# Gated feed-forward halves around recurrent and attention mixing for 264 tokens

A Trainium2 kernel in Tile, and a series of changes to it. Each change is traced through the code, then its result is given.

The kernel carries 256 prompt tokens and 8 decode tokens through a half-step feed-forward layer, a mixing layer with a chunked recurrence and attention, a second feed-forward layer and a final normalisation. `gemm` streams weight chunks in over `SP`, `A` and `V` split each into a high and a low part, and `TE` sums three products per 128-column slice of a chunk in a bank of PSUM. In the mixing layer the tasks are Python generators, and `tick`, called between weight chunks, resumes each task once, so that a step between two `yield`s is issued as one piece. The small matmuls of these tasks share the `NM = 5` slots of the tag `m`. Tile derives the waits between engines and the release of slots from the order in which the code issues the accesses.

## The inputs

The reference program's inputs, by name, type and shape:

~~~text
x_prompt: float32 [1, 256, 2048]
x_sample: float32 [8, 1, 2048]
cache_k: float32 [1, 8, 128, 4, 64]
cache_v: float32 [1, 8, 128, 4, 64]
state_wkv: float32 [1, 8, 16, 64, 64]
state_shift: float32 [1, 8, 3328]
rel_bias: float32 [32, 16]
ffn1_norm: float32 [1, 2048]
ffn1_w_gate: float32 [1, 2048, 5504]
ffn1_w_up: float32 [1, 2048, 5504]
ffn1_w_down: float32 [1, 5504, 2048]
mix_norm: float32 [1, 2048]
w_in: float32 [1, 2048, 4864]
attn_sinks: float32 [1, 16]
shift_mu: float32 [1, 3328]
decay_w0: float32 [1, 1024]
decay_w2: float32 [1, 64, 1024]
aaa_a0: float32 [1, 1024]
aaa_a2: float32 [1, 64, 1024]
gate_g2: float32 [1, 128, 1024]
key_k: float32 [1, 1024]
key_a: float32 [1, 1024]
bonus_r_k: float32 [1, 16, 64]
ln_x_w: float32 [1, 1024]
ln_x_b: float32 [1, 1024]
w_out: float32 [1, 2048, 2048]
ffn2_norm: float32 [1, 2048]
ffn2_w_gate: float32 [1, 2048, 5504]
ffn2_w_up: float32 [1, 2048, 5504]
ffn2_w_down: float32 [1, 5504, 2048]
final_norm: float32 [2048]
~~~

## The kernel

This version passes the check below. Parts that the changes do not touch are left out, as marked.

~~~python
import math
from contextlib import ExitStack, nullcontext
import numpy as np
import concourse.bass as bass
import concourse.tile as tile
from concourse import mybir
F32 = mybir.dt.float32
F32R = mybir.dt.float32r
AF = mybir.ActivationFunctionType
ALU = mybir.AluOpType
AX = mybir.AxisListType
P = 128
NP = 256
NB = 8
T = NP + NB
D = 2048
KD = 16
FF = 5504
NF = 43
NPAIR = 8
NSH = 26
NIN = 38
HALF = (slice(0, 64), slice(64, 128))
PARTS = [8, 7, 7, 7, 7, 7]
BATCH = [2, 2, 2, 2]
CH, NRAW, NHL = 4, 6, 4
NACC, NM = 3, 5
NH, NQ, NT, NLD = 16, 8, 16, 6
ROW = 320
NWARM = 11
NGM, NKR, NUV, NTT, NBT = 10, 5, 3, 2, 5
NSTEP = 4
DWAIT = (11, 11, 11, 3)
PW = (2, 1, 3, 2, 9)
ALPHA = math.exp(-0.5)
LKV = 26
SEQ = [('b', 0), ('b', 1), ('b', 2), ('b', 3), ('kv', 0), ('kv', 1), ('kv', 2), ('kv', 3), ('q', 0), ('q', 1), ('q', 2), ('q', 3), ('q', 4), ('q', 5), ('q', 6), ('q', 7)]
PASS = [[0,1,2,3],[4,5,6,7],[8,9,10,11,12,13,14,15]]
VG1, VGM, VG2, VGF = 0, 16, 32, 48
VMU, VKK, VKA, VA0, VRK, VLW, VLB, VSK, VSD = 64, 90, 98, 106, 114, 122, 130, 138, 154
NVEC = 155
CID, CBO, CCM, CMK = 0, 128, 256, 384
def body(tc, I, O):
    nc = tc.nc
    V, A, G, TE, SP = nc.vector, nc.scalar, nc.gpsimd, nc.tensor, nc.sync
    cnt = [0]
    big = [None]
    def uid(s):
        cnt[0] += 1
        return f"{s}{cnt[0]}"
    def tt(e, out, a, b, op):
        return e.tensor_tensor(out=out, in0=a, in1=b, op=op)
    def stt(out, a, s, b, op0, op1):
        return V.scalar_tensor_tensor(out=out, in0=a, scalar=s, in1=b, op0=op0, op1=op1)
    def ts(e, out, a, s1, op0, s2=None, op1=None):
        k = {} if op1 is None else dict(op1=op1)
        e.tensor_scalar(out=out, in0=a, scalar1=s1, scalar2=s2, op0=op0, **k)
    def act(out, in_, f, **k):
        return A.activation(out=out, in_=in_, func=f, **k)
    def bc(ap, shape):
        return ap.broadcast_to(list(shape))
    def mm(out, lhsT, rhs, start=True, stop=True, **k):
        return TE.matmul(out, lhsT, rhs, start=start, stop=stop, **k)
    def behind(i):
        tc.add_manual_dep(i.ins, big[0].ins.name, mybir.DependencyInfo(mybir.DependencyClass.NoSync, mybir.DependencyReason.SCHED_ONLY))
        return i
    tasks = []
    def tick(hold=()):
        for g in list(tasks):
            if g not in hold and next(g, tasks) is tasks:
                tasks.remove(g)
    def drain(only, hold=()):
        while any(g in only for g in tasks):
            tick(hold)
    def spawn(g):
        tasks.append(g)
        return g
    def pause(n):
        for _ in range(n):
            yield
    with ExitStack() as ctx:
        cp = ctx.enter_context(tc.tile_pool(name="cp", bufs=1))
        sp = ctx.enter_context(tc.tile_pool(name="sp", bufs=1))
        wp = ctx.enter_context(tc.tile_pool(name="wp", bufs=1))
        pp = ctx.enter_context(tc.tile_pool(name="pp", bufs=1, space=bass.MemoryType.PSUM))
        dp = ctx.enter_context(tc.tile_pool(name="dp", bufs=1, space=bass.MemoryType.DRAM))
        cur = [None]
        def blk(tag, n, dt=F32):
            t = sp.tile([P, n * ROW + (16 if tag == "y" else 0)], dt, tag=tag, bufs=1, name=uid(tag))
            return [t[:, j * ROW:j * ROW + T] for j in range(n)]
        def pairs(*rows):
            return [(t[j], t[j - 1]) for t in rows for j in range(len(t) - 1, 0, -2)]
        def tmp(shape=(P, T), dt=F32):
            pool, n = cur[0]
            return pool.tile(list(shape), dt, tag="t", bufs=n, name=uid("t"))
        def acc():
            return pp.tile([P, 512], F32, tag="acc", bufs=NACC, name=uid("acc"))
        def mp():
            return pp.tile([P, 512], F32, tag="m", bufs=NM, name=uid("m"))
        def chunk(src, n, e, ahead=True):
            w = n * P
            with tc.high_priority() if ahead else nullcontext():
                raw = wp.tile([P, CH * P], F32, tag="raw", bufs=NRAW, name=uid("raw"))
                hi = wp.tile([P, CH * P], F32R, tag="hi", bufs=NHL, name=uid("hi"))
                lo = wp.tile([P, CH * P], F32R, tag="lo", bufs=NHL, name=uid("lo"))
                SP.dma_start(raw[:, :w], src)
                A.copy(hi[:, :w], raw[:, :w])
                tt(e, lo[:, :w], raw[:, :w], hi[:, :w].bitcast(F32), ALU.subtract)
            return hi, lo
        def gemm(ps, src, xs, step=None, rng=None, ahead=True, ready=None):
            n = len(xs)
            for k0 in range(0, n, CH):
                k1 = min(n, k0 + CH)
                if rng and k0 not in rng:
                    continue
                hi, lo = ready or chunk(src[:, k0 * P:k1 * P], k1 - k0, V, ahead)
                for k in range(k0, k1):
                    xh, xl = xs[k]
                    c = slice((k - k0) * P, (k - k0 + 1) * P)
                    mm(ps[:, :T], hi[:, c], xh, k == 0, False)
                    mm(ps[:, :T], hi[:, c], xl, False, False)
                    big[0] = mm(ps[:, :T], lo[:, c], xh, False, k == n - 1)
                if step:
                    step()
        vec = cp.tile([P, NVEC], F32, name="vec")
        C = cp.tile([P, 512], F32, name="C")
        ss = cp.tile([P, NSH, NB], F32, name="ss")
        ones = cp.tile([P, P], F32, name="ones")
        G.memset(ones, 1.0)
        eps = cp.tile([P, 2], F32, name="eps")
        G.memset(eps[:, 0:1], 1e-5)
        G.memset(eps[:, 1:2], 64e-5)
        act(eps[:, 0:1], eps[:, 0:1], AF.Copy)
        warm = mp()
        for _ in range(NWARM):
            mm(warm[:, :P], ones, ones)
        def vc(i):
            return vec[:, i:i + 1]
        class Norm:
            def __init__(self, col, to=None, sq=None, most=2, gains=None):
                self.gains = vec[:, col:col + KD] if gains is None else gains
                self.most, self.xs, self.sums = most, [], [[], []]
                self.to, self.sq, self.free = to, sq, []
            def split(self, x, pin=False):
                k = len(self.xs)
                g = self.gains[:, k:k + 1]
                hi, lo = self.to[k]
                keep = tc.keep_in_program_order if pin else lambda i: i
                ins = keep(act(hi, x, AF.Copy, scale=g))
                keep(stt(lo, x, g, hi.bitcast(F32), ALU.mult, ALU.subtract))
                self.xs.append((hi, lo))
                return ins
            def square(self, x, e=0, pin=False):
                if not (self.sums[0] or self.sums[1] or self.free):
                    self.free = list(self.sq)
# ... lines 156 to 167 left out
            def rstd(self, r):
                ps = mp()
                p = self.sums[0] + self.sums[1]
                for i, q in enumerate(p):
                    mm(ps[:, :T], ones, q, i == 0, i == len(p) - 1)
                act(r, ps[:, :T], AF.Sqrt, scale=1.0 / D, bias=eps[:, 0:1])
                V.reciprocal(r, r)
                return r
        def early(pi):
            keep = tc.keep_in_program_order
            if pi == 1:
                keep(A.dma_start(vec, I["vec"]))
                keep(A.dma_start(C, I["cst"]))
                keep(A.dma_start(ss, I["shs"]))
        copies = [(n, c, b) for n, c in (("ks", "ck"), ("vs", "cv")) for b in range(NB)]
        def copy_one():
            n, c, b = copies.pop()
            tc.keep_in_program_order(A.dma_start(O[n][b, 0:127, :], I[c][b, 1:128, :]))
        def hblock(nf):
            h = cur[0][0].tile([P, max(PARTS), 2, ROW], F32R, tag="h", bufs=2, name=uid("h"))
            return [(h[:, k, 1, :T], h[:, k, 0, :T]) for k in reversed(range(nf))]
        def ffn(nrm, xr, gu, dn, nxt, load, begin=None, side=None, ready=None):
            rstd = None
            f0 = 0
            for pi, nf in enumerate(PARTS):
                hs = hblock(nf)
                late = []
                if begin:
                    early(pi)
                first = pi == 0
                if first:
                    banks = [acc() for _ in range(NACC)] + [mp() for _ in range(NM)]
# ... lines 200 to 202 left out
                    for k0 in range(0, KD, CH):
# ... lines 204 to 206 left out
                        for i, ps in enumerate(banks):
                            with tc.issue_after(at.ins) if begin and k0 == 0 < i else nullcontext():
                                gemm(ps, gu[i // 2, i % 2], xs, rng=(k0,), ahead=False, ready=ready)
                            ready = None
# ... lines 211 to 217 left out
                for f in range(f0 + n0 if first else f0, f0 + nf):
# ... lines 219 to 221 left out
                        def step():
                            for k in [x for _, x in zip(range(2), sq)]:
                                nrm.square(xr[k], k % 2, True)
# ... lines 225 to 239 left out
                    for j, pg, pu in now:
                        E = V if last else G
                        g = tmp()
                        tt(V, g, pg, rstd, ALU.mult)
                        s = tmp()
                        act(s, g, AF.Silu)
                        u = tmp()
                        tt(V, u, pu, rstd, ALU.mult)
                        tt(E, u, u, s, ALU.mult)
                        hi, lo = hs[j - f0]
                        A.copy(hi, u)
                        tt(E, lo, u, hi.bitcast(F32), ALU.subtract)
                if pi == len(PARTS) - 1:
                    nrm.xs = None
                for o in range(KD):
                    ps = acc()
                    gemm(ps, dn[o, :, f0 * P:(f0 + nf) * P], hs)
                    stt(xr[o], ps[:, :T], 0.5, xr[o], ALU.mult, ALU.add)
                    if pi == len(PARTS) - 1:
                        nxt(o)
                f0 += nf
        def first_ffn(n2):
            def load(k0):
                return n1.split(xr[k0], True)
            def nxt(o):
                n2.split(xr[o])
                n2.square(xr[o])
                A.dma_start(xsp[o], xr[o])
            with tc.tile_pool(name="f1", bufs=1) as fp:
                cur[0] = (fp, NH)
                x0 = fp.tile([P, KD + T], F32, name="x0")
                A.dma_start(x0, I["x0"])
                n1 = Norm(VG1, pairs(*xs4), ob, gains=x0[:, 0:KD])
                xr = [x0[:, KD:]]
                at = load(0)
                with tc.issue_after(at.ins):
                    first = chunk(I["gu1"][0, 0][:, 0:CH * P], CH, V, False)
                for e, j0, j1 in ((A, 1, 2), (SP, 2, 4)):
                    xg = fp.tile([P, j1 - j0, T], F32, name=uid("x"))
                    e.dma_start(xg, I["xT"][:, j0:j1, :])
                    xr += [xg[:, j] for j in range(j1 - j0)]
                def more(q):
                    xg = fp.tile([P, 4, T], F32, tag="x", bufs=3, name=uid("x"))
                    tc.keep_in_program_order(A.dma_start(xg, I["xT"][:, q * 4:q * 4 + 4, :]))
                    xr.extend(xg[:, j] for j in range(4))
                ffn(n1, xr, I["gu1"], I["dn1"], nxt, load, more, None, first)
        def dec_state(fp, XR):
# ... lines 287 to 289 left out
            def bj(i):
                return bc(XR[:, i:i + 1, :], shp)
            for k in range(64 // n):
                r = slice(k * n, k * n + n)
                S, t1, t2 = (fp.tile(list(shp), F32, tag="sd", bufs=9, name=uid("sd")) for _ in range(3))
# ... lines 295 to 303 left out
        def mixing(n2, n3, XD, XR):
            with tc.tile_pool(name="mx", bufs=1) as mx:
                cur[0] = (mx, NT)
                return mixing_body(mx, n2, n3, XD, XR)
        def mixing_body(mx, n2, n3, XD, XR):
            def fix(shape, name):
                return mx.tile(list(shape), F32, name=name)
            def ring(shape, tag, bufs):
                return mx.tile(list(shape), F32, tag=tag, bufs=bufs, name=uid(tag))
            def load(src, shape):
                t = ring(shape, "ld", NLD)
                SP.dma_start(t, src)
                return t
# ... lines 317 to 326 left out
            PJ = [fix((P, 268), f"pj{i}") for i in range(3)]
# ... lines 328 to 342 left out
            scr = [dp.tile([BATCH[b] * 16, 1024], F32, tag=f"sa{b}", name=f"sa{b}") for b in range(nbat)]
            mixed = [None] * 16
            have = [False]
            def win(t):
                ps = acc()
                gemm(ps, I["win"][t], n2.xs, tick)
                if not have[0]:
                    n2.rstd(rs)
                    have[0] = True
                return ps
            def shifted(t, d):
                ps = win(t)
                pj = PJ[t % 3]
                with tc.high_priority():
                    tt(V, pj[:, 1:1 + T], ps[:, :T], rs, ALU.mult)
                G.tensor_copy(shc[:, t, :], pj[:, NP:NP + NB + 1])
                act(d[:, :NP], pj[:, 0:NP], AF.Copy, scale=vc(VMU + t))
                A.copy(d[:, NP:], ss[:, t, :])
                stt(d, pj[:, 1:1 + T], nmu[:, t:t + 1], d, ALU.mult, ALU.add)
                return d
            la, sgl = fix((P, T), "la"), fix((P, T), "sgl")
            class Batch:
                pass
            def c4(x):
                return x[:, :NP].rearrange("p (c t) -> p c t", c=4)
            def prep(p, bt, k, xrr, xk, xv):
                lw = load(I["lw"][p], (P, 256))
                zp = mp()
                mm(zp[:, :T], lw[0:65, 0:P], tw[0:65, :])
                ap = mp()
                mm(ap[:, :T], lw[:, P:2 * P], la)
                sg, a = tmp(), tmp()
                act(sg, zp[:, :T], AF.Tanh, scale=0.5)
                ts(G, sg, sg, 0.5, ALU.mult, 0.5, ALU.add)
                act(a, ap[:, :T], AF.Tanh, scale=0.5, bias=half[:, 8 + p:9 + p])
                kk, b = tmp(), tmp()
                act(kk, xk, AF.Copy, scale=vc(VKK + p))
                act(b, kk, AF.Square)
                yield from pause(PW[0])
                nps = mp()
                mm(nps[:, :T], bo, b)
# ... lines 384 to 400 left out
                BK, KR = ring((P, 4, 3, 64), "bk", 2), ring((P, 3, 4, 64), "kr", NKR)
# ... lines 402 to 451 left out
                for e in range(2):
                    for h in range(2):
                        A.copy(KR[HALF[h], 0, e:4:2, :],
                               kp[HALF[e], :256].rearrange("p (c t) -> p c t", c=2)[:, :, HALF[h]])
                bp = mp()
                for c in range(4):
                    TE.transpose(bp[:, c * P:(c + 1) * P], BK[:, c, 0:2, :], ident)
                bp = bp.rearrange("p (c t) -> p c t", c=4)
                BT = ring((P, 4, P), "BT", NBT)
                A.copy(BT[:, :, HALF[0]], bp[:, :, HALF[0]])
                for h in range(2):
                    A.copy(BT[HALF[h], :, HALF[1]], bp[HALF[1 - h], :, HALF[1]])
                bt.BT[k] = BT
                yield
                gv = mp()
                for c in range(4):
                    for h in range(2):
                        r, o = HALF[h], HALF[1 - h]
                        mm(gv[r, c * 64:c * 64 + 64], bt.Gm[k][h][o, c, 0:64], bt.UV[o, c, k, r])
                A.copy(KR[:, 2], gv[:, :256].rearrange("p (c t) -> p c t", c=4))
                dps = mp()
                for i in range(NB):
                    for h in range(2):
                        r = HALF[h]
                        mm(dps[r, 2 * i:2 * i + 2], st[i // 4][r, i % 4, :], XD[r, 6:8, p, i])
                dv = dps[:, 0:16].rearrange("p (b s) -> p s b", s=2)
                A.copy(XD[:, 0, p, :], dv[:, 0])
                tt(G, dq, dq, XD[:, 0:4:3, p, :], ALU.mult)
                tt(V, dq[:, 0], dv[:, 1], dq[:, 0], ALU.subtract)
                tt(G, XD[:, 7, p, :], dq[:, 0], dq[:, 1], ALU.add)
                yield
                bt.left -= 1
            def newbatch(i):
                bt = Batch()
                n = BATCH[i]
                bt.i, bt.n, bt.left, bt.p0, bt.near = i, n, n, sum(BATCH[:i]), 0
                bt.KR, bt.bv = [None] * n, [None] * n
                bt.Gm = [[None, None] for _ in range(n)]
                bt.BT = [None] * n
                bt.UV = ring((P, 4, n, P), "uv", NUV)
                return bt
            def chain(bt):
# ... lines 494 to 499 left out
                X = ring((ng * nr, 32, 32), "X", 1)
                Y = ring((ng * nr, nj, 32), "Xt", 1)
# ... lines 502 to 505 left out
                TT = ring((P, n * 4, 64), "TT", NTT)
# ... lines 507 to 509 left out
                for s in range(1, 31):
# ... lines 511 to 513 left out
                    keep = behind if s == 1 else lambda i: i
                    keep(tt(V, t, bc(X[:, s:s + 1, s + 1:], shp), bc(Y[:, :m, s:s + 1], shp), ALU.mult))
                    tt(V, Y[:, :m, s + 1:], Y[:, :m, s + 1:], t, ALU.add)
                    if s % NSTEP == 0:
                        yield
                YT = X[:, 0:nj, :]
                V.transpose(YT, Y)
                W, PT = ring((P, n, 3, 64), "W", 1), ring((P, n, 3, 64), "PT", 1)
                TN = PT.rearrange("p k c t -> p (k c t)")[:, :n * 128].rearrange("p (m t) -> p m t", t=32)
                tt(V, TN.rearrange("p m (j g) -> p m j g", g=ng), YT.rearrange("p j (m g) -> p m j g", g=ng),
                   bc(unit.rearrange("p (j g) -> p j g", g=ng).unsqueeze(1), (P, n * 4, nj, ng)), ALU.add)
                V.transpose(TT[:, :, 32:64], TN)
                for h in range(2):
                    x = h * 64
                    V.transpose(TT[x:x + 32, :, 0:32], TN[x:x + 32])
                yield from pause(7)
                ps = mp()
                for k in range(n):
                    for c in range(4):
                        for h in range(2):
                            j = k * 4 + c
                            mm(ps[h * 64 + 32:h * 64 + 64, j * 32:j * 32 + 32],
                               bt.Gm[k][h][h * 64:h * 64 + 32, c, 32:64], TN[h * 64:h * 64 + 32, j, :])
                zs = W.rearrange("p k c t -> p (k c t)")[:, :n * 128].rearrange("p (m t) -> p m t", t=32)
                for h in range(2):
                    r = slice(h * 64 + 32, h * 64 + 64)
                    A.copy(zs[r], ps[r, :n * P].rearrange("p (c t) -> p c t", t=32))
                yield
                ps = mp()
                for j in range(4 * n):
                    for h in range(2):
                        r = slice(h * 64 + 32, h * 64 + 64)
                        mm(ps[h * 64:h * 64 + 32, j * 32:j * 32 + 32], zs[r, j, :], TT[r, j, 32:64])
                for h in range(2):
                    r = slice(h * 64, h * 64 + 32)
                    A.copy(TT[r, :, 32:64], ps[r, :n * P].rearrange("p (c t) -> p c t", t=32))
                yield
                Ys = [yb[bt.p0 + k] for k in range(n)]
                uv = bt.UV
                N = ring((P, n, 4, 64), "N", 1)
                wus = [mp() for _ in range(n)]
                for k in range(n):
                    for c in range(4):
                        for h in range(2):
                            r = HALF[h]
                            mm(wus[k][r, c * P:c * P + P], TT[r, k * 4 + c, :], bt.KR[k][r, 0:3:2, c, :])
                for k in range(n):
                    v = wus[k].rearrange("p (c t) -> p c t", c=4)
                    (A.copy, V.tensor_copy)[k % 2](W[:, k], v[:, 1:4, 0:64])
                for k in range(n):
                    v = wus[k].rearrange("p (c t) -> p c t", c=4)
                    for h in range(2):
                        (V.tensor_copy, A.copy)[h](uv[HALF[h], :, k, HALF[h]], v[HALF[h], :, 64:128])
                yield
                pbs = [mp() for _ in range(n)]
                for k in range(n):
                    for c in range(1, 4):
                        x = (c - 1) * P
                        for h in range(2):
                            r = HALF[h]
                            mm(pbs[k][r, x:x + 64], W[r, k, c - 1, :], bt.BT[k][r, c, r])
                        for h in range(2):
                            r = HALF[h]
                            mm(pbs[k][r, x + 64:x + P], W[r, k, c - 1, :], bt.Gm[k][h][r, c, 64:128])
                for k in range(n):
                    v = pbs[k][:, :384].rearrange("p (c t) -> p c t", c=3)
                    A.copy(PT[:, k], v[:, :, 0:64])
                    tt(V, bt.KR[k][:, 1, 1:4, :], v[:, :, 64:128], bt.KR[k][:, 1, 1:4, :], ALU.add)
                pN, pY = mp(), mp()
                for k in range(n):
                    for c in range(4):
                        x = (k * 4 + c) * 64
                        for h in range(2):
                            r = HALF[h]
                            mm(pN[r, x:x + 64], bt.BT[k][:, c, r], uv[:, c, k, r])
                for k in range(n):
                    for c in range(4):
                        x = (k * 4 + c) * 64
                        for h in range(2):
                            r = HALF[h]
                            mm(pY[r, x:x + 64], uv[:, c, k, r], bt.Gm[k][h][:, c, 64:128],
                               k + c == 0, c == 0, skip_group_check=True)
                tt(V, N, pN[:, :n * 256].rearrange("p (k c t) -> p k c t", k=n, c=4),
                   bc(wc[:, bt.p0:bt.p0 + n, :].unsqueeze(3), (P, n, 4, 64)), ALU.mult)
                yield
                S = N[:, :, 0, :]
                for c in range(1, 4):
                    ps = mp()
                    for k in range(n):
                        for h in range(2):
                            r = HALF[h]
                            mm(ps[r, k * 64:k * 64 + 64], PT[r, k, c - 1, :], S[r, k])
                    for k in range(n):
                        for h in range(2):
                            r = HALF[h]
                            x = (k * 4 + c) * 64
                            mm(pY[r, x:x + 64], S[r, k], bt.KR[k][r, 1, c, :], False, True, skip_group_check=True)
                    Z, Sn = ring((P, n, 64), "Z", 2), ring((P, n, 64), "S", 3)
                    for k in range(n):
                        stt(Z[:, k], S[:, k], wc[:, bt.p0 + k, c:c + 1], N[:, k, c, :], ALU.mult, ALU.add)
                    for k in range(n):
                        stt(Sn[:, k], ps[:, k * 64:k * 64 + 64], wc[:, bt.p0 + k, c:c + 1], Z[:, k], ALU.mult, ALU.add)
                    S = Sn
                    yield
                for k in range(n):
                    A.copy(Ys[k][:, :NP], pY[:, k * NP:(k + 1) * NP])
                    A.copy(Ys[k][:, NP:T], XD[:, 7, bt.p0 + k, :])
                for k in range(n):
                    A.dma_start(O["wkvp"][bt.p0 + k], S[:, k])
                g2s = [load(I["g2"][bt.p0 + k], (P, P)) for k in range(n)]
                gps = []
                gs = [gnorm(Ys[k]) for k in range(n)]
                for _ in range(PW[3] + 1):
                    for g in gs:
                        next(g)
                    yield
                for k in range(n):
                    p, o = bt.p0 + k, Ys[k]
                    gp = mp()
                    mm(gp[:, :T], g2s[k], sgl)
                    stt(o, o, vc(VLW + p), bt.bv[k], ALU.mult, ALU.add)
                    stt(o, o, vc(VLB + p), gp[:, :T], ALU.add, ALU.mult)
                    mixed[p] = o
                if len(bts) == nbat and bt is bts[-1]:
                    ps = mp()
                    xt = mp()
                    for i in range(5):
                        TE.transpose((ps, xt)[i > 3][0:64, i % 4 * P:i % 4 * P + P], XD[:, i, :, :], ident)
                    for h in range(2):
                        A.copy(XR[HALF[h], 0:4], ps[0:64].rearrange("p (c t) -> p c t", c=4)[:, :, HALF[h]])
                        A.copy(XR[HALF[h], 4], xt[0:64, HALF[h]])
                yield
            def gnorm(y):
                yp = mp()
                mm(yp[:, :T], cm, y)
                r = tmp()
                act(r, yp[:, :T], AF.Square)
                yield from pause(PW[3])
                vp = mp()
                mm(vp[:, :T], bo, r)
                act(r, vp[:, :T], AF.Sqrt, scale=1.0 / 64, bias=eps[:, 1:2])
                V.reciprocal(r, r)
                tt(V, y, yp[:, :T], r, ALU.mult)
                yield
            kT, Vt = [None] * 2, [None] * 2
            dkv = fix((P, 2, 2, NB), "dkv")
            kvn = [None] * 2
            def kvtask(w, p, xs):
                for h in range(2):
                    r = HALF[h]
                    A.dma_start(O[("kp", "vp")[w]][p, r], xs[h % len(xs)][r, P:NP])
                    G.tensor_copy(dkv[r, w, p, :], xs[h % len(xs)][r, NP:T])
                yield
                x = xs[0]
# ... lines 668 to 842 left out
            n2.xs = None
            xr = blk("x1", 8) + blk("x0", 8)
            for o in range(KD):
                SP.dma_start(xr[o], xsp[o])
            def split(i, to):
                hi, lo = to
                n = T if i < 8 else NP
                A.copy(hi[:, :n], mixed[i][:, :n])
                tt((G, V)[i % 2], lo[:, :n], mixed[i][:, :n], hi[:, :n].bitcast(F32), ALU.subtract)
                mixed[i] = (hi, lo)
            def need(ks):
                return [g for i, g in enumerate(bat) if any(k // 2 == i for k in ks)] + (att[:8] if max(ks) > 7 else [])
            k0 = 0
            late = []
            n3.to = pairs(blk("y", 8, F32R))
            for pi, ks in enumerate(PASS):
                drain(need(ks))
                if ks[0] > 7:
                    late.append(blk("kv", 6, F32R))
                to = pairs(*(late + xs4[:2] if ks[0] > 7 else xs4[pi:pi + 1]))
                with tc.high_priority():
                    for k, t in zip(ks, to):
                        split(k, t)
                if ks[0] > 7:
                    drain(att)
                    with tc.high_priority():
                        for k in ks:
                            hi, lo = mixed[k]
                            src = odv[0][:, (k - 8) // 4, :, k % 4]
                            A.copy(hi[:, NP:], src)
                            tt((G, V)[k % 2], lo[:, NP:], src, hi[:, NP:].bitcast(F32), ALU.subtract)
                for o in range(KD):
                    ps = acc()
                    gemm(ps, I["wout"][o, :, k0 * P:(k0 + len(ks)) * P], [mixed[k] for k in ks], tick)
                    with tc.high_priority():
                        tt(V, xr[o], ps[:, :T], xr[o], ALU.add)
                    if pi == len(PASS) - 1 and o < CH:
                        n3.split(xr[o])
                for k in ks:
                    mixed[k] = None
                k0 += len(ks)
            n3.to += pairs(blk("o", 8, F32R), *late, *xs4[:2])
            return xr
        def second_ffn(n3, xr, XR):
            fin = Norm(VGF, most=3)
            def load(k):
                if k >= CH:
                    n3.split(xr[k], True)
            with tc.tile_pool(name="f2", bufs=1) as fp:
                cur[0] = (fp, NH)
                ys = [fp.tile([P, 4, T], F32, tag="y", bufs=4, name=uid("y")) for _ in range(4)]
                rt = fp.tile([88, 48], F32, name="rt")
                sq = fp.tile([P, NQ, T], F32, name="sq")
                n3.sq = fin.sq = [sq[:, j] for j in range(NQ)]
                def nxt(o):
                    fin.square(xr[o])
                    if o == 0:
                        act(rt[:, 7:8], fin.sums[0][0][0:88, 0:1], AF.Sqrt)
                    act(ys[o // 4][:, o % 4], xr[o], AF.Copy, scale=vc(VGF + o))
                side = dec_state(fp, XR)
                ffn(n3, xr, I["gu2"], I["dn2"], nxt, load, None, side)
                assert next(side, side) is side
                p = fin.sums[0]
                sm, rp, hot = mp(), mp(), mp()
                for i, q in enumerate(p):
                    for j in range(3):
                        mm(sm[0:88, j:j + 1], q[:, j * 88:j * 88 + 88], ones[:, 0:1], i + j == 0, i == 1, skip_group_check=True)
                for _ in range(3):
                    mm(hot[:, :P], ones, p[1][:, :P])
                act(rt[:, 0:3], sm[0:88, 0:3], AF.Sqrt, scale=1.0 / D, bias=eps[0:88, 0:1])
                V.reciprocal(rt[:, 0:3], rt[:, 0:3])
                for j in range(3):
                    mm(rp[:, j * 88:j * 88 + 88], bc(rt[:, j:j + 1], (88, P)), C[0:88, CID:CID + 88])
                rb, again = tmp(), mp()
                for j in range(3):
                    mm(again[:, j * 88:j * 88 + 88], bc(rt[:, j:j + 1], (88, P)), C[0:88, CID:CID + 88])
                A.copy(rb, again[:, :T])
                for i, (e, o, n) in enumerate(((V, 0, 1), (V, 1, 1), (V, 2, 2), (V, 4, 4), (G, 8, 1), (V, 9, 2), (G, 11, 1), (V, 12, 3), (G, 15, 1))):
                    y = ys[o // 4][:, o % 4:o % 4 + n]
                    r = rb if e is G else rp[:, :T]
                    tt(e, y, y, bc(r.unsqueeze(1), (P, n, T)), ALU.mult)
                    (SP, A)[i % 2].dma_start(O["yT"][:, o:o + n, :], y)
        xsp = [dp.tile([P, T], F32, tag=f"xsp{o}", name=f"xsp{o}") for o in range(KD)]
        xs4 = [blk(f"x{i}", 8, F32R) for i in (3, 2, 1, 0)]
        kvb, ob, yb = blk("kv", 6), blk("o", 8), blk("y", 8)
        n2, n3 = Norm(VGM, pairs(*xs4), ob), Norm(VG2)
        first_ffn(n2)
        with tc.tile_pool(name="dx", bufs=1) as dx:
            XD = dx.tile([P, 8, NPAIR, NB], F32, name="XD")
            XR = dx.tile([P, 5, 64], F32, name="XR")
            second_ffn(n3, mixing(n2, n3, XD, XR), XR)
OUTS = dict(yT=(P, KD, T), kp=(2, P, P), vp=(2, P, P), ks=(NB, P, 256), vs=(NB, P, 256),
            wkvp=(NPAIR, P, 64), wkvs=(P, 64, 64), sh=(P, NSH, NB + 1))
def _sources():
    att, o = 1536, []
    t = lambda s: np.arange(s, s + P)
    o += [t(att + 3072), t(att + 3200)]
    for p in range(8):
        o += [t(att + j * 1024 + p * P) for j in range(3)]
    o += [t(1024), t(1152), t(1280), t(1408)]
    for q in range(8):
        o.append(_qcols(q))
    return np.concatenate(o)
def _qcols(t):
    p, i = t // 4, t % 4
    return np.concatenate([np.arange(h * 64, h * 64 + 64) for h in (8 * p + i, 8 * p + 4 + i)])
def _buckets():
    n = np.arange(0, 129)
    large = 16 + (np.log(np.maximum(n, 1) / 16.0) / math.log(8.0) * 16).astype(np.int64)
    return np.where(n < 16, n, np.minimum(large, 31))
# ... lines 953 to 997 left out
def unlay(o):
    y = o["yT"].transpose(2, 1, 0).reshape(T, D)
    kv = lambda x: np.ascontiguousarray(x.reshape(2, 2, 64, P).transpose(3, 0, 1, 2)).reshape(1, 1, P, 4, 64)
    wp = o["wkvp"].reshape(16, 64, 64).transpose(0, 2, 1)[None, None]
    ws = o["wkvs"].reshape(2, 8, NB, 64, 64).transpose(2, 1, 0, 3, 4).reshape(1, NB, 16, 64, 64)
    sh = np.empty((9, NSH * P), np.float32)
    sh[:, _sources()[:NSH * P] - 1536] = o["sh"].transpose(2, 1, 0).reshape(9, NSH * P)
    c = np.ascontiguousarray
    return (c(y[None, :NP]), c(y[NP:, None]), kv(o["kp"]), kv(o["vp"]), c(wp), c(sh[None, None, 0]),
            c(o["ks"].reshape(1, NB, P, 4, 64)), c(o["vs"].reshape(1, NB, P, 4, 64)), c(ws), c(sh[None, 1:]))
def kernel(**inputs):
    import concourse.bacc as bacc
    from concourse.bass_utils import run_bass_kernel_spmd
    arrays = layout({k: np.asarray(v) for k, v in inputs.items()})
    nc = bacc.Bacc("TRN2", target_bir_lowering=False, num_devices=1, dynamic_dma_scratch_size=1024)
    I = {k: nc.dram_tensor("in_" + k, v.shape, mybir.dt.from_np(v.dtype), kind="ExternalInput").ap()
         for k, v in arrays.items()}
    O = {k: nc.dram_tensor("out_" + k, s, F32, kind="ExternalOutput").ap() for k, s in OUTS.items()}
    with tile.TileContext(nc, schedule_with_timeline_sim=True) as tc:
        body(tc, I, O)
    r = run_bass_kernel_spmd(nc, [{"in_" + k: v for k, v in arrays.items()}], core_ids=[0])
    return unlay({k: np.asarray(r.results[0]["out_" + k]) for k in OUTS})
~~~

## The check

Each version is built for the chip and then run in the instruction-level simulator with its race detector on. The run must end, and the outputs must be finite and agree with the reference within bounds. A version can fail by a data race (a PSUM bank conflict among them), a semaphore race, a deadlock, NaN or inf, wrong values, a read of memory that it has not written, or a refusal by the build. The simulator fills memory that was never written with NaN and refuses most reads of bytes that still belong to an earlier tile. Tile gives a tile its slot at its first write; tiles of one tag take their slots in the order in which the code first writes them, while other ready work may be reordered; a deadlock over slots is found when the kernel is built.

## Change 1, to the kernel above

~~~diff
--- before.py
+++ after.py
@@ -616,7 +616,8 @@
                     S = Sn
                     yield
                 for k in range(n):
-                    A.copy(Ys[k][:, :NP], pY[:, k * NP:(k + 1) * NP])
+                    for h in range(2):
+                        (A.copy, V.tensor_copy)[h](Ys[k][HALF[h], :NP], pY[HALF[1 - h], k * NP:(k + 1) * NP])
                     A.copy(Ys[k][:, NP:T], XD[:, 7, bt.p0 + k, :])
                 for k in range(n):
                     A.dma_start(O["wkvp"][bt.p0 + k], S[:, k])
~~~

The change splits the copy of `pY` into `Ys[k]` by partition halves, one on `A` and one on `V`, each reading the half opposite to the one it writes. Two things are to be checked: whether the half of `pY` read for each `HALF[h]` is the half into which the matmuls put that head, and whether the two engines' reads of the `pY` bank are kept apart.

For head `h` both groups of matmuls name `pY[r, x:x + 64]` with `r = HALF[h]`: the opening ones read `uv[:, c, k, r]`, and the ones in the loop over `c` read `S[r, k]`. Rows 0 to 63 of `pY` therefore hold head 0, and rows 64 to 127 hold head 1. The new copy fills `Ys[k][HALF[h], :NP]` from `pY[HALF[1 - h], k * NP:(k + 1) * NP]`. Rows 0 to 63 of `Ys[k]` receive head 1 and rows 64 to 127 receive head 0, in all 256 prompt columns.

`A` reads rows 64 to 127 of the bank and `V` reads rows 0 to 63. These are different quadrants, which the Trainium skill's PSUM page lets two engines access at the same time. This place holds.

No later line exchanges the rows. `stt(o, o, vc(VLW + p), bt.bv[k], ALU.mult, ALU.add)` applies per-row parameters to the other head's values, and `mixed[p] = o` carries them on to `wout`. Columns `NP:T` come from `XD[:, 7, bt.p0 + k, :]`, so only the prompt tokens are spoiled.

Verdict: it gives wrong values.

Result: the version gave wrong values.

~~~text
output 0 (1, 256, 2048): relative error 1.336e+00 (under 2e-2 is asked for); farthest at (0, 45, 1941): 78.28392028808594 for -59.628379821777344
output 1 (8, 1, 2048): relative error 3.789e-06 (under 2e-2 is asked for); farthest at (5, 0, 1001): 8.406416893005371 for 8.407013893127441
output 2 (1, 1, 128, 4, 64): relative error 1.252e-06 (under 2e-2 is asked for); farthest at (0, 0, 24, 1, 1): -1.3357287645339966 for -1.3357371091842651
output 3 (1, 1, 128, 4, 64): relative error 1.261e-06 (under 2e-2 is asked for); farthest at (0, 0, 120, 3, 12): -0.5355622172355652 for -0.5355696678161621
output 4 (1, 1, 16, 64, 64): relative error 4.975e-06 (under 2e-2 is asked for); farthest at (0, 0, 1, 23, 53): 9.890426635742188 for 9.89051342010498
[cut]
~~~

## Change 2, to the kernel above

~~~diff
--- before.py
+++ after.py
@@ -463,17 +463,15 @@
                     A.copy(BT[HALF[h], :, HALF[1]], bp[HALF[1 - h], :, HALF[1]])
                 bt.BT[k] = BT
                 yield
-                gv = mp()
-                for c in range(4):
+                gv, dps = mp(), mp()
+                for i in range(NB):
+                    c, g = i // 2, i % 2
                     for h in range(2):
                         r, o = HALF[h], HALF[1 - h]
-                        mm(gv[r, c * 64:c * 64 + 64], bt.Gm[k][h][o, c, 0:64], bt.UV[o, c, k, r])
+                        mm(dps[r, 2 * i:2 * i + 2], st[i // 4][r, i % 4, :], XD[r, 6:8, p, i])
+                        if h == g:
+                            mm(gv[r, c * 64:c * 64 + 64], bt.Gm[k][h][o, c, 0:64], bt.UV[o, c, k, r])
                 A.copy(KR[:, 2], gv[:, :256].rearrange("p (c t) -> p c t", c=4))
-                dps = mp()
-                for i in range(NB):
-                    for h in range(2):
-                        r = HALF[h]
-                        mm(dps[r, 2 * i:2 * i + 2], st[i // 4][r, i % 4, :], XD[r, 6:8, p, i])
                 dv = dps[:, 0:16].rearrange("p (b s) -> p s b", s=2)
                 A.copy(XD[:, 0, p, :], dv[:, 0])
                 tt(G, dq, dq, XD[:, 0:4:3, p, :], ALU.mult)
~~~

The change interleaves the matmuls into `gv` and `dps` in one loop over `NB`, with both `m` tiles taken together and the copy into `KR[:, 2]` after the loop. Two things are to be checked: whether the test `h == g` issues each block of `gv` exactly once, and whether the `m` slots can always be granted with `dps` first written before `gv` and both held.

The loop runs `i` from 0 to 7 with `c, g = i // 2, i % 2`, which gives each pair of `c` in 0 to 3 and `g` in 0 and 1 once. Inside, `h == g` is true for one `h`, so eight blocks `gv[r, c * 64:c * 64 + 64]` are issued, one per chunk and half. They fill the 256 columns that the copy into `KR[:, 2]` reads after the loop. `dps` gets columns `2 * i:2 * i + 2` in both halves, 16 in all. Every matmul here has its default `start`; the Trainium skill's PSUM page says that this clears written bits and not data, and no block is accumulated into.

`mp` has `NM = 5` slots. No `yield` stands between the first matmul into `dps` and the last reader of `dv`, so no other task's `m` tile is first written in between. The readers write `KR`, `XD` and `dq` and ask for no further `m` slot. Across its `yield`s a chain carries `pY`, and later two `yp`; even one chain's `pY` beside another's two `yp` leaves two slots, one for `dps` and one for `gv`. `zp` and `ap` in the same task already take two slots together.

Verdict: it passes the check.

Result: the version passed the check.

## Change 3, to the kernel above

~~~diff
--- before.py
+++ after.py
@@ -635,13 +635,17 @@
                     stt(o, o, vc(VLB + p), gp[:, :T], ALU.add, ALU.mult)
                     mixed[p] = o
                 if len(bts) == nbat and bt is bts[-1]:
-                    ps = mp()
-                    xt = mp()
-                    for i in range(5):
-                        TE.transpose((ps, xt)[i > 3][0:64, i % 4 * P:i % 4 * P + P], XD[:, i, :, :], ident)
-                    for h in range(2):
-                        A.copy(XR[HALF[h], 0:4], ps[0:64].rearrange("p (c t) -> p c t", c=4)[:, :, HALF[h]])
-                        A.copy(XR[HALF[h], 4], xt[0:64, HALF[h]])
+                    spawn(turned())
+                yield
+            def turned():
+                yield from pause(3)
+                ps, xt = mp(), mp()
+                for i in range(5):
+                    TE.transpose((ps, xt)[i > 3][0:64, i % 4 * P:i % 4 * P + P], XD[:, i, :, :], ident)
+                yield
+                for h in range(2):
+                    A.copy(XR[HALF[h], 0:4], ps[0:64].rearrange("p (c t) -> p c t", c=4)[:, :, HALF[h]])
+                    A.copy(XR[HALF[h], 4], xt[0:64, HALF[h]])
                 yield
             def gnorm(y):
                 yp = mp()
@@ -881,6 +885,7 @@
                 for k in ks:
                     mixed[k] = None
                 k0 += len(ks)
+            drain(list(tasks))
             n3.to += pairs(blk("o", 8, F32R), *late, *xs4[:2])
             return xr
         def second_ffn(n3, xr, XR):
~~~

The change moves the transposes of `XD` and the copies into `XR` from the end of `chain` to a spawned task `turned`, and drains the remaining tasks before `mixing_body` returns. Two things are to be checked: whether `turned` has issued every write of `XR` before `dec_state` reads it, and whether the `m` slots of `ps` and `xt` can be held across its `yield`.

The last chain sets `mixed[p] = o` and calls `spawn(turned())` in one step, with no `yield` between. The first two lists of `PASS` split `mixed[0]` to `mixed[7]`, so every chain has passed that step before the loop over `PASS` ends, and `turned` has been put in `tasks`. It needs three resumes for `pause(3)`, a fourth for the five transposes and a fifth for the four copies, which cover both halves of `XR[:, 0:4]` and `XR[:, 4]`. `drain(list(tasks))` ticks until every task listed has ended. `second_ffn(n3, mixing(n2, n3, XD, XR), XR)` evaluates `mixing` first, so all writes of `XR` stand in the code before `dec_state` reads it through `bj`.

`ps` and `xt` are written in the fourth resume and read in the fifth, so two of `NM = 5` slots are held for one tick and three remain; the chain itself holds its two `yp` for `PW[3]` = 2 ticks shortly before. The chain's `pY`, `yp` and `gp` were read before `spawn`. The copies write `XR`, a tile of the pool `dx`, and wait for no ring slot; the `wout` sums take `acc` slots.

Verdict: it passes the check.

Result: the version passed the check.

## Change 4, on top of change 3

This one passes the check and is taken as given; later changes start from it.

~~~diff
--- before.py
+++ after.py
@@ -32,6 +32,7 @@
 NSTEP = 4
 DWAIT = (11, 11, 11, 3)
 PW = (2, 1, 3, 2, 9)
+LAG = (8, 7, 7, 7)
 ALPHA = math.exp(-0.5)
 LKV = 26
 SEQ = [('b', 0), ('b', 1), ('b', 2), ('b', 3), ('kv', 0), ('kv', 1), ('kv', 2), ('kv', 3), ('q', 0), ('q', 1), ('q', 2), ('q', 3), ('q', 4), ('q', 5), ('q', 6), ('q', 7)]
@@ -463,17 +464,15 @@
                     A.copy(BT[HALF[h], :, HALF[1]], bp[HALF[1 - h], :, HALF[1]])
                 bt.BT[k] = BT
                 yield
-                gv = mp()
-                for c in range(4):
+                gv, dps = mp(), mp()
+                for i in range(NB):
+                    c, g = i // 2, i % 2
                     for h in range(2):
                         r, o = HALF[h], HALF[1 - h]
-                        mm(gv[r, c * 64:c * 64 + 64], bt.Gm[k][h][o, c, 0:64], bt.UV[o, c, k, r])
+                        mm(dps[r, 2 * i:2 * i + 2], st[i // 4][r, i % 4, :], XD[r, 6:8, p, i])
+                        if h == g:
+                            mm(gv[r, c * 64:c * 64 + 64], bt.Gm[k][h][o, c, 0:64], bt.UV[o, c, k, r])
                 A.copy(KR[:, 2], gv[:, :256].rearrange("p (c t) -> p c t", c=4))
-                dps = mp()
-                for i in range(NB):
-                    for h in range(2):
-                        r = HALF[h]
-                        mm(dps[r, 2 * i:2 * i + 2], st[i // 4][r, i % 4, :], XD[r, 6:8, p, i])
                 dv = dps[:, 0:16].rearrange("p (b s) -> p s b", s=2)
                 A.copy(XD[:, 0, p, :], dv[:, 0])
                 tt(G, dq, dq, XD[:, 0:4:3, p, :], ALU.mult)
@@ -526,7 +525,7 @@
                 for h in range(2):
                     x = h * 64
                     V.transpose(TT[x:x + 32, :, 0:32], TN[x:x + 32])
-                yield from pause(7)
+                yield from pause(LAG[bt.i])
                 ps = mp()
                 for k in range(n):
                     for c in range(4):
@@ -547,7 +546,7 @@
                 for h in range(2):
                     r = slice(h * 64, h * 64 + 32)
                     A.copy(TT[r, :, 32:64], ps[r, :n * P].rearrange("p (c t) -> p c t", t=32))
-                yield
+                yield from pause(2)
                 Ys = [yb[bt.p0 + k] for k in range(n)]
                 uv = bt.UV
                 N = ring((P, n, 4, 64), "N", 1)
@@ -590,8 +589,7 @@
                     for c in range(4):
                         x = (k * 4 + c) * 64
                         for h in range(2):
-                            r = HALF[h]
-                            mm(pY[r, x:x + 64], uv[:, c, k, r], bt.Gm[k][h][:, c, 64:128],
+                            mm(pY[HALF[1 - h], x:x + 64], uv[:, c, k, HALF[h]], bt.Gm[k][h][:, c, 64:128],
                                k + c == 0, c == 0, skip_group_check=True)
                 tt(V, N, pN[:, :n * 256].rearrange("p (k c t) -> p k c t", k=n, c=4),
                    bc(wc[:, bt.p0:bt.p0 + n, :].unsqueeze(3), (P, n, 4, 64)), ALU.mult)
@@ -600,14 +598,11 @@
                 for c in range(1, 4):
                     ps = mp()
                     for k in range(n):
+                        x = (k * 4 + c) * 64
                         for h in range(2):
-                            r = HALF[h]
+                            r, o = HALF[h], HALF[1 - h]
                             mm(ps[r, k * 64:k * 64 + 64], PT[r, k, c - 1, :], S[r, k])
-                    for k in range(n):
-                        for h in range(2):
-                            r = HALF[h]
-                            x = (k * 4 + c) * 64
-                            mm(pY[r, x:x + 64], S[r, k], bt.KR[k][r, 1, c, :], False, True, skip_group_check=True)
+                            mm(pY[o, x:x + 64], S[r, k], bt.KR[k][r, 1, c, :], False, True, skip_group_check=True)
                     Z, Sn = ring((P, n, 64), "Z", 2), ring((P, n, 64), "S", 3)
                     for k in range(n):
                         stt(Z[:, k], S[:, k], wc[:, bt.p0 + k, c:c + 1], N[:, k, c, :], ALU.mult, ALU.add)
@@ -616,7 +611,8 @@
                     S = Sn
                     yield
                 for k in range(n):
-                    A.copy(Ys[k][:, :NP], pY[:, k * NP:(k + 1) * NP])
+                    for h in range(2):
+                        (A.copy, V.tensor_copy)[h](Ys[k][HALF[h], :NP], pY[HALF[1 - h], k * NP:(k + 1) * NP])
                     A.copy(Ys[k][:, NP:T], XD[:, 7, bt.p0 + k, :])
                 for k in range(n):
                     A.dma_start(O["wkvp"][bt.p0 + k], S[:, k])
~~~

## Change 5, on top of change 4

~~~diff
--- before.py
+++ after.py
@@ -464,15 +464,17 @@
                     A.copy(BT[HALF[h], :, HALF[1]], bp[HALF[1 - h], :, HALF[1]])
                 bt.BT[k] = BT
                 yield
-                gv, dps = mp(), mp()
-                for i in range(NB):
-                    c, g = i // 2, i % 2
+                gv = mp()
+                for c in range(4):
                     for h in range(2):
                         r, o = HALF[h], HALF[1 - h]
+                        mm(gv[r, c * 64:c * 64 + 64], bt.Gm[k][h][o, c, 0:64], bt.UV[o, c, k, r])
+                A.copy(KR[:, 2], gv[:, :256].rearrange("p (c t) -> p c t", c=4))
+                dps = mp()
+                for i in range(NB):
+                    for h in range(2):
+                        r = HALF[h]
                         mm(dps[r, 2 * i:2 * i + 2], st[i // 4][r, i % 4, :], XD[r, 6:8, p, i])
-                        if h == g:
-                            mm(gv[r, c * 64:c * 64 + 64], bt.Gm[k][h][o, c, 0:64], bt.UV[o, c, k, r])
-                A.copy(KR[:, 2], gv[:, :256].rearrange("p (c t) -> p c t", c=4))
                 dv = dps[:, 0:16].rearrange("p (b s) -> p s b", s=2)
                 A.copy(XD[:, 0, p, :], dv[:, 0])
                 tt(G, dq, dq, XD[:, 0:4:3, p, :], ALU.mult)
@@ -550,34 +552,35 @@
                 Ys = [yb[bt.p0 + k] for k in range(n)]
                 uv = bt.UV
                 N = ring((P, n, 4, 64), "N", 1)
-                wus = [mp() for _ in range(n)]
+                ub, wb = mp(), mp()
                 for k in range(n):
                     for c in range(4):
+                        x = (k * 4 + c) * 64
                         for h in range(2):
-                            r = HALF[h]
-                            mm(wus[k][r, c * P:c * P + P], TT[r, k * 4 + c, :], bt.KR[k][r, 0:3:2, c, :])
-                for k in range(n):
-                    v = wus[k].rearrange("p (c t) -> p c t", c=4)
-                    (A.copy, V.tensor_copy)[k % 2](W[:, k], v[:, 1:4, 0:64])
-                for k in range(n):
-                    v = wus[k].rearrange("p (c t) -> p c t", c=4)
-                    for h in range(2):
-                        (V.tensor_copy, A.copy)[h](uv[HALF[h], :, k, HALF[h]], v[HALF[h], :, 64:128])
-                yield
-                pbs = [mp() for _ in range(n)]
+                            r, o = HALF[h], HALF[1 - h]
+                            mm(ub[o, x:x + 64], TT[r, k * 4 + c, :], bt.KR[k][r, 2, c, :])
+                            if c:
+                                mm(wb[r, x:x + 64], TT[r, k * 4 + c, :], bt.KR[k][r, 0, c, :])
+                v = wb[:, :n * 256].rearrange("p (k c t) -> p k c t", k=n, c=4)
+                A.copy(W, v[:, :, 1:4, :])
+                v = ub[:, :n * 256].rearrange("p (k c t) -> p c k t", k=n, c=4)
+                for h in range(2):
+                    (V.tensor_copy, A.copy)[h](uv[HALF[h], :, :, HALF[h]], v[HALF[1 - h]])
+                yield from pause(2)
+                pb, gb = mp(), mp()
                 for k in range(n):
                     for c in range(1, 4):
-                        x = (c - 1) * P
+                        x = (k * 3 + c - 1) * 64
                         for h in range(2):
-                            r = HALF[h]
-                            mm(pbs[k][r, x:x + 64], W[r, k, c - 1, :], bt.BT[k][r, c, r])
-                        for h in range(2):
-                            r = HALF[h]
-                            mm(pbs[k][r, x + 64:x + P], W[r, k, c - 1, :], bt.Gm[k][h][r, c, 64:128])
+                            r, o = HALF[h], HALF[1 - h]
+                            mm(pb[o, x:x + 64], W[r, k, c - 1, :], bt.BT[k][r, c, r])
+                            mm(gb[r, x:x + 64], W[r, k, c - 1, :], bt.Gm[k][h][r, c, 64:128])
+                v = pb[:, :n * 192].rearrange("p (k c t) -> p k c t", k=n, c=3)
+                for h in range(2):
+                    A.copy(PT[HALF[h]], v[HALF[1 - h]])
+                v = gb[:, :n * 192].rearrange("p (k c t) -> p k c t", k=n, c=3)
                 for k in range(n):
-                    v = pbs[k][:, :384].rearrange("p (c t) -> p c t", c=3)
-                    A.copy(PT[:, k], v[:, :, 0:64])
-                    tt(V, bt.KR[k][:, 1, 1:4, :], v[:, :, 64:128], bt.KR[k][:, 1, 1:4, :], ALU.add)
+                    tt(V, bt.KR[k][:, 1, 1:4, :], v[:, k], bt.KR[k][:, 1, 1:4, :], ALU.add)
                 pN, pY = mp(), mp()
                 for k in range(n):
                     for c in range(4):
~~~

The change issues the `gv` matmuls and their copy before `dps` again, and replaces `wus` and `pbs` with the packed tiles `ub`, `wb`, `pb` and `gb`. Two things are to be checked: whether each copy reads the halves and columns that the matmuls wrote for that head, pair and chunk, and whether `KR[:, 2]` and the `m` slots are ready in the order in which `chain` needs them.

`ub[o, x:x + 64]` holds head `h` in half `1 - h`, at `x = (k * 4 + c) * 64`, from `KR` index 2. The copy into `uv[HALF[h], :, :, HALF[h]]` reads `v[HALF[1 - h]]` in the order `p c k t`, which is the order of `uv`. `wb[r, ...]` holds index 0 for `c` from 1 to 3, and `v[:, :, 1:4, :]` leaves out the unwritten blocks of chunk 0. `pb` and `gb` use `x = (k * 3 + c - 1) * 64`, 384 columns. `PT[HALF[h]]` takes `v[HALF[1 - h]]`, matching `pb[o, ...]`, and `KR` takes `v[:, k]` of `gb[r, ...]` in the same rows.

`A.copy(KR[:, 2], ...)` stays in the same step of `prep` and moves ahead of `dps`. The chain's `yield`s before `ub` are unchanged, so the write still stands before the read in the code.

`gv` is read before `dps` is first written. `ub` and `wb` take two `m` slots, as `wus` did with `n` = 2, and are read before `pause(2)`; `pb` and `gb` are read before `pN` and `pY`. No `m` tile crosses the added tick, and with it the last read of `PT` comes at most 23 `yield`s after the sweep begins, under 24 + 7; for the third chain it comes after 22, under the 16 + 7 that `DWAIT` = 3 leaves before the last chain's first write of `PT`.

Verdict: it passes the check.

Result: the version passed the check.

## Change 6, on top of change 4

~~~diff
--- before.py
+++ after.py
@@ -550,34 +550,35 @@
                 Ys = [yb[bt.p0 + k] for k in range(n)]
                 uv = bt.UV
                 N = ring((P, n, 4, 64), "N", 1)
-                wus = [mp() for _ in range(n)]
+                ub, wb = mp(), mp()
                 for k in range(n):
                     for c in range(4):
+                        x = (k * 4 + c) * 64
                         for h in range(2):
-                            r = HALF[h]
-                            mm(wus[k][r, c * P:c * P + P], TT[r, k * 4 + c, :], bt.KR[k][r, 0:3:2, c, :])
-                for k in range(n):
-                    v = wus[k].rearrange("p (c t) -> p c t", c=4)
-                    (A.copy, V.tensor_copy)[k % 2](W[:, k], v[:, 1:4, 0:64])
-                for k in range(n):
-                    v = wus[k].rearrange("p (c t) -> p c t", c=4)
-                    for h in range(2):
-                        (V.tensor_copy, A.copy)[h](uv[HALF[h], :, k, HALF[h]], v[HALF[h], :, 64:128])
-                yield
-                pbs = [mp() for _ in range(n)]
+                            r, o = HALF[h], HALF[1 - h]
+                            mm(ub[o, x:x + 64], TT[r, k * 4 + c, :], bt.KR[k][r, 2, c, :])
+                            if c:
+                                mm(wb[r, x:x + 64], TT[r, k * 4 + c, :], bt.KR[k][r, 0, c, :])
+                v = wb[:, :n * 256].rearrange("p (k c t) -> p k c t", k=n, c=4)
+                A.copy(W, v[:, :, 1:4, :])
+                v = ub[:, :n * 256].rearrange("p (k c t) -> p c k t", k=n, c=4)
+                for h in range(2):
+                    (V.tensor_copy, A.copy)[h](uv[HALF[h], :, :, HALF[h]], v[HALF[1 - h]])
+                yield from pause(2)
+                pb, gb = mp(), mp()
                 for k in range(n):
                     for c in range(1, 4):
-                        x = (c - 1) * P
+                        x = (k * 3 + c - 1) * 64
                         for h in range(2):
-                            r = HALF[h]
-                            mm(pbs[k][r, x:x + 64], W[r, k, c - 1, :], bt.BT[k][r, c, r])
-                        for h in range(2):
-                            r = HALF[h]
-                            mm(pbs[k][r, x + 64:x + P], W[r, k, c - 1, :], bt.Gm[k][h][r, c, 64:128])
+                            r, o = HALF[h], HALF[1 - h]
+                            mm(pb[o, x:x + 64], W[r, k, c - 1, :], bt.BT[k][r, c, r])
+                            mm(gb[r, x:x + 64], W[r, k, c - 1, :], bt.Gm[k][h][r, c, 64:128])
+                v = pb[:, :n * 192].rearrange("p (k c t) -> p k c t", k=n, c=3)
+                for h in range(2):
+                    A.copy(PT[HALF[h]], v[HALF[1 - h]])
+                v = gb[:, :n * 192].rearrange("p (k c t) -> p k c t", k=n, c=3)
                 for k in range(n):
-                    v = pbs[k][:, :384].rearrange("p (c t) -> p c t", c=3)
-                    A.copy(PT[:, k], v[:, :, 0:64])
-                    tt(V, bt.KR[k][:, 1, 1:4, :], v[:, :, 64:128], bt.KR[k][:, 1, 1:4, :], ALU.add)
+                    tt(V, bt.KR[k][:, 1, 1:4, :], v[:, k], bt.KR[k][:, 1, 1:4, :], ALU.add)
                 pN, pY = mp(), mp()
                 for k in range(n):
                     for c in range(4):
~~~

The change replaces `wus` and `pbs` in `chain` with the packed tiles `ub`, `wb`, `pb` and `gb`, while `prep` keeps its interleaved `gv` and `dps` matmuls. Two things are to be checked: whether the halves and columns written in the four tiles are those read into `W`, `uv`, `PT` and `KR`, and whether `m` slots can be granted in first-write order beside `gv` and `dps`.

With `r, o = HALF[h], HALF[1 - h]`, `ub[o, x:x + 64]` receives the product with `bt.KR[k][r, 2, c, :]`, and the copy into `uv[HALF[h], :, :, HALF[h]]` reads `v[HALF[1 - h]]`, the half just written. `x = (k * 4 + c) * 64` fills 512 columns, one bank. `wb[r, ...]` is written for chunks 1 to 3 only, and `W` takes `v[:, :, 1:4, :]`, those three. In `pb` and `gb` the blocks lie at `(k * 3 + c - 1) * 64`, which `"p (k c t) -> p k c t"` with `c=3` unfolds. `PT[HALF[h]]` reads the half opposite, where `pb[o, ...]` put it; `gb[r, ...]` goes row for row into `KR[k][:, 1, 1:4, :]`.

`tick` resumes one task at a time. `prep` writes `dps` and `gv` and reads both without a `yield`, so their readers stand before any `m` tile that a chain writes next. The chain's step takes `ub`, then `wb`, and its three copies stand before `pause(2)`. `pb` and `gb` are read before `pN` and `pY` are first written. Each pair needs two of `NM = 5` slots, and none of these four tiles is carried across a `yield`. With the added tick the last read of `PT` comes at most 23 `yield`s after the sweep begins, under 24 + 7; for the third chain it comes after 22, under the 16 + 7 that `DWAIT` = 3 leaves before the last chain's first write of `PT`.

Verdict: it passes the check.

Result: the version passed the check.
